# A change to a kernel

A Trainium2 kernel in raw Bass. Each change is traced through the code before it is run; then its result is given, and at the end why.

## The inputs

From the reference program:

~~~python
D_MODEL = 1024
BATCH = 1
SEQ = 512
DEPTH = 1
N_HEADS = 8
N_KV_HEADS = 2
HEAD_DIM = 64
GQA_GROUP = N_HEADS // N_KV_HEADS
ATTN_DIM = N_HEADS * HEAD_DIM
KV_DIM = N_KV_HEADS * HEAD_DIM
WINDOW = 128
ATTN_BLOCK = 128
ROT_DIM = HEAD_DIM // 4
ROPE_THETA = 500000.0
CONV_DIM = D_MODEL // 2
CONV_WIDTH = 3
SPLIT_SIZES = (ATTN_DIM, KV_DIM, KV_DIM, CONV_DIM, CONV_DIM, CONV_DIM, D_MODEL, D_MODEL)
PROJ_WIDTH = sum(SPLIT_SIZES)
SPLIT_POINTS = tuple(int(v) for v in np.cumsum(SPLIT_SIZES)[:-1])
N_GROUPS = 4
EXPERTS_PER_GROUP = 8
N_EXPERTS = N_GROUPS * EXPERTS_PER_GROUP
TOP_K = 2
D_FF_EXPERT = D_MODEL // 4
MOE_BLOCK = 128
NORM_EPS = 1e-6
MASK_VALUE = -1e30
DEPTH_2 = 2
ROPE_DIM = HEAD_DIM // 4
Q_BLOCK = 128
D_FF = 4 * D_MODEL
A_HEADS = 8
A_NOPE = HEAD_DIM - ROPE_DIM
A_KV_RANK = 256
IDX_HEADS = 8
IDX_DIM = 64
TOPK_MAX = 256
B_HEADS = 8
C_HEADS = 16
C_KV_GROUPS = 2
C_HPG = C_HEADS // C_KV_GROUPS
CMP_LEN = 32
CMP_STRIDE = 16
CMP_HIDDEN = 2 * HEAD_DIM
def setup_inputs(seed=0):
    out = dict(first_inputs(seed))
    for name, value in second_inputs(seed + 1).items():
        if name != "x":
            out[name + "_2"] = value
    return out
def setup_inputs(seed=0):
    import zlib
    import numpy as np
    out = dict(_drawn_inputs(seed))
    spreads = {}
    factors = {'q_norm_g': 6.533,
     'k_norm_g': 6.849,
     'attn_sink': 8.0,
     'b_router_group': 7.468,
     'b_router_expert': 4.617,
     'attn_norm_2': 3.842,
     'a_kv_norm_2': 8.0,
     'a_kidx_norm_2': 6.146,
     'c_b_gate_2': 18.426,
     'c_pe_k_2': 134.875,
     'c_pe_v_2': 188.552,
     'final_norm_2': 22.824,
     'mlp_norm_2': 4.717}
    for name, (base, spread) in spreads.items():
        noise = np.random.default_rng([zlib.crc32(name.encode()), seed]).standard_normal(out[name].shape)
        drawn = base * np.exp(spread * noise) if base else spread * noise
        out[name] = __import__('jax').numpy.asarray(drawn.astype(out[name].dtype))
    for name, factor in factors.items():
        out[name] = (out[name] * factor).astype(out[name].dtype)
    return out
~~~

## The kernel

This version passes the check below. Parts that the changes do not touch are left out, as marked.

~~~python
import concourse.bass as bass
from concourse import mybir
from concourse.alu_op_type import AluOpType as ALU
from contextlib import ExitStack
import numpy as np
F32 = mybir.dt.float32
F32R = mybir.dt.float32r
I32 = mybir.dt.int32
ACT = mybir.ActivationFunctionType
X = mybir.AxisListType.X
P = 128
T = 512
NT = T // P
D = 1024
KD = D // P
HD = 64
ROT = 8
EPS = 1e-6
NEG = -1e30
SCALE = HD ** -0.5
E = 32
G = 4
EG = E // G
F_E = 256
SPILL = 7
NB = E + SPILL
TABW = 40
F = 4096
# ... lines 29 to 35 stand in the diff
SLOT = 4096
GELU_C = float((2 / np.pi) ** 0.5)
TAKEN = -3e38
CONST = {}
_at = 0
for _n, _w in (("ident", P), ("before", P), ("upto", T), ("band", 3 * P), ("causal", T), ("cmp", NT * 32),
               ("cmpok", NT), ("cos", NT * ROT), ("sin", NT * ROT), ("iota", E), ("token", NT)):
    CONST[_n] = (_at, _at + _w)
    _at += _w
NCONST = _at
GAINS = {"norm1_g": 0, "norm2_g": 8, "attn0": 16, "mlp0": 24, "attn1": 32, "mlp1": 40}
NORMS = tuple(GAINS)
CONVW, CONVB = 48, 60
PAR = {}
_at = 0
for _n, _w in (("qk_gain", 640), ("router_b", 36), ("final", D), ("sink", 8), ("forget_b", 8), ("ckv_gain", 256),
               ("kidx_gain", 64), ("gate_b", 48), ("router_w", KD * 36), ("cmp_w2", 2 * HD)):
    PAR[_n] = (_at, _at + _w)
    _at += _w
NPAR = _at
def constants():
    c = np.zeros((P, NCONST), np.float32)
    p, j = np.arange(P)[:, None], np.arange(P)[None, :]
    def put(name, a):
        c[:, CONST[name][0]:CONST[name][1]] = a
    put("ident", p == j)
    put("before", p < j)
    put("upto", np.concatenate([p <= j, np.ones((P, T - P), bool)], 1))
    band = np.zeros((P, 3 * P), np.float32)
    band[:, :P] = np.where(j >= p, 0, NEG)
    band[:, 2 * P:] = np.where(j <= p, 0, NEG)
    put("band", band)
    put("causal", np.concatenate([np.zeros((P, T - P)), np.where(j <= p, 0, NEG)], 1))
    t = (np.arange(NT)[None, :] * P + p)
    n = np.arange(32)
    ok = (n[None, None, :] * CMP_STRIDE + CMP_LEN - 1 <= t[:, :, None]) & (n < N_CMP)[None, None, :]
    put("cmp", np.where(ok, 0, NEG).reshape(P, -1))
    put("cmpok", t >= CMP_LEN - 1)
    inv = np.float32(500000.0) ** (-np.arange(0, 2 * ROT, 2, dtype=np.float32) / np.float32(2 * ROT))
    ang = t.astype(np.float32)[:, :, None] * inv.astype(np.float32)[None, None, :]
    put("cos", np.cos(ang).reshape(P, -1))
    put("sin", np.sin(ang).reshape(P, -1))
    put("iota", np.arange(E)[None, :] - 64.0 + 0 * p)
    put("token", t)
    return c
EIGHTHS = 8
UP_JOBS, DOWN_JOBS = NF // EIGHTHS, 2 * NT
def mlp_steps():
    steps, job = [], 0
    order = [("up", 0)]
    for e in range(1, EIGHTHS):
        order += [("up", e), ("down", e - 1)]
    for kind, e in order + [("down", EIGHTHS - 1)]:
        steps.append((kind, e, job))
        job += UP_JOBS if kind == "up" else DOWN_JOBS
    return steps
MLP_STEPS = mlp_steps()
MLP_JOBS = EIGHTHS * (UP_JOBS + DOWN_JOBS)
JOBS, WIDTH = {}, {}
_at = 0
for _n, _w in (("vec", 1),
               ("norm0", KD), ("q", NT), ("kv", NT), ("cc", 4), ("cx", 4), ("cb", 4), ("ga", KD),
               ("turn_q", 5), ("gc", KD), ("turn_o0", 4), ("merge", 2 * KD), ("wo", NT), ("tail1", NT + KD),
               ("logits", 1), ("ranks", 1), ("moe", 5 * NB),
               ("norm2", KD), ("ai", NT), ("ax", NT), ("aq", NT), ("bv", NT), ("turn_small", 4), ("kh", 4), ("vh", NT),
               ("turn_qi", 4), ("forget", 1), ("index", 8 * (NT - 1)), ("bq", 4), ("turn_aq", 4), ("bk", 4),
               ("turn_o1", KD), ("ao", 3 * NT), ("tail3", NT + KD),
               ("mlp0", MLP_JOBS - NT), ("tail4", NT + KD),
               ("nk", 2 * NT), ("nv", 2 * NT), ("nq", 4 * NT), ("turn_nk", 2), ("turn_nq", 8), ("cmp", 9),
               ("turn_o2", KD), ("no", 3 * NT), ("tail5", NT + KD), ("mlp1", MLP_JOBS)):
    JOBS[_n], WIDTH[_n] = _at, _w
    _at += _w
TAIL = {"wo": 1, "ao": 3, "mlp0": 4, "no": 5}
SPLIT_NORMS = (3, 4, 5)
def job(stage, i):
    n = i - WIDTH[stage]
    return JOBS[stage] + i if n < 0 else JOBS[f"tail{TAIL[stage]}"] + (0, 1, 2, 5)[n]
def norm_turn(n, t, half):
    if n in TAIL.values():
        return JOBS[f"tail{n}"] + (3, 6, 8, 10)[t] + half
# ... lines 116 to 196 left out
def build(nc, w, out):
    ctx = ExitStack()
    with ctx:
# ... lines 200 to 207 left out
        def sem(name):
            return ctx.enter_context(nc.semaphore(name))
# ... lines 210 to 244 left out
                got[name] = big[:, at:at + n]
                at += n
            assert at <= BIG, at
            return got
        a1 = carve((("qk", 2560), ("v", 512), ("qT", 2048), ("kT", 512), ("u", 2056), ("conv", 2048),
                    ("ga", 4096), ("gc", 4096)))
        qk = a1["qk"].rearrange("p (t n) -> p t n", t=NT)
        v1 = a1["v"].rearrange("p (t n) -> p t n", t=NT)
        qT1 = a1["qT"].rearrange("p (j n) -> p j n", j=4)
        kT1 = a1["kT"]
        u = a1["u"].rearrange("p (m n) -> p m n", m=4)
        conv = a1["conv"].rearrange("p (m n) -> p m n", m=4)
        ga = a1["ga"].rearrange("p (m n) -> p m n", m=KD)
        gc = a1["gc"].rearrange("p (m n) -> p m n", m=KD)
        attnT = a1["qk"][:, 0:2048].rearrange("p (c n) -> p c n", c=4)
        moe_parts = (("logit", 144), ("w1", 512), ("w2", 512), ("w3", 512), ("oh1", 128), ("oh2", 128), ("asg", 128),
                    ("rank", 128), ("cnt", 32), ("spill", 32), ("incl", 32), ("obase", 32), ("s", 256), ("xg", 2048),
                    ("xT", 2048), ("sg", 512), ("hid", 512), ("hidT", 512), ("y", 2048), ("picked", NT * D))
        a2 = carve(moe_parts)
        a3 = carve((("bv", 2048), ("bqT", 2048), ("bkT", 2048), ("aqT", 2048), ("kiT", 512), ("krT", 512),
                    ("ckvT", 1024), ("wb", 64), ("sel", 1152), ("kh", 2048), ("vh", 2048),
                    ("ncum", 512), ("sp", 96)))
        a4 = carve((("qT", 4096), ("kT2", 1024), ("win", 3072), ("weights", 4096), ("kv", 3072), ("gate", 192),
                    ("kcBD", 64), ("vcBD", 256), ("hid", 512), ("cmpst", 64), ("cmpout", 512)))
        hT_hi = over("hT_hi", [P, KD, T], "hT", 0)
        hT_lo = over("hT_lo", [P, KD, T], "big", 0)
        w_hi = [over(f"w_hi{i}", [P, 2048], "big", 4096 + 2048 * i) for i in range(2)]
        w_lo = [over(f"w_lo{i}", [P, 2048], "big", 8192 + 2048 * i) for i in range(2)]
        hid_hi = [over(f"hid_hi{i}", [P, UP_JOBS, T], *at) for i, at in enumerate((("tok", 0), ("big", 12288)))]
        hid_lo = [over(f"hid_lo{i}", [P, UP_JOBS, T], *at) for i, at in enumerate((("tok", 2048), ("big", 14336)))]
        x_loaded = [sem(f"x_loaded{i}") for i in range(NT)]
        const_loaded = sem("const_loaded")
        params_loaded = sem("params_loaded")
        w_arrived = [sem(f"w_arrived{i}") for i in range(RING)]
        proj_ready = sem("proj_ready")
        proj_evacuated = [sem(f"proj_evacuated{i}") for i in range(2)]
        sumsq_ready = sem("sumsq_ready")
        mean_ready = sem("mean_ready")
        root_ready = sem("root_ready")
        rstd_ready = sem("rstd_ready")
        normed = sem("normed")
        head_mean = sem("head_mean")
        head_root = sem("head_root")
        heads_ready = sem("heads_ready")
        scores_ready = sem("scores_ready")
        masked = sem("masked")
        probs_ready = sem("probs_ready")
        turned = sem("turned")
        turned_copied = sem("turned_copied")
        values_ready = sem("values_ready")
        inverted = sem("inverted")
        factor_ready = sem("factor_ready")
        out_taken = [sem(f"out_taken{i}") for i in range(2)]
        normed_hi = sem("normed_hi")
        normed_lo = sem("normed_lo")
        out_hi = sem("out_hi")
        out_lo = sem("out_lo")
        weight_hi = sem("weight_hi")
        weight_lo = sem("weight_lo")
        squared = sem("squared")
        hidden_hi = sem("hidden_hi")
        hidden_lo = sem("hidden_lo")
        logits_shifted = sem("logits_shifted")
        logits_exp = sem("logits_exp")
        assigned = sem("assigned")
        slots_ready = sem("slots_ready")
        table_zeroed = sem("table_zeroed")
        zeros_made = sem("zeros_made")
        rows_stored = sem("rows_stored")
        scattered = sem("scattered")
        table_loaded = sem("table_loaded")
        gathered = [sem(f"gathered{i}") for i in range(2)]
        gu_ready = sem("gu_ready")
        gu_taken = sem("gu_taken")
        silu_ready = sem("silu_ready")
        y_written = [sem(f"y_written{i}") for i in range(2)]
        picked = [sem(f"picked{i}") for i in range(NT)]
        combined = sem("combined")
        forget_z = sem("forget_z")
        forget_ln = sem("forget_ln")
# ... lines 325 to 331 stand in the diff
        merged = sem("merged")
        gu_arrived = [sem(f"gu_arrived{i}") for i in range(2)]
        dn_arrived = [sem(f"dn_arrived{i}") for i in range(2)]
        hidden_part = sem("hidden_part")
        latent_zeroed = sem("latent_zeroed")
        latent_weights = sem("latent_weights")
        cmp_zeroed = sem("cmp_zeroed")
        cmp_added = sem("cmp_added")
        dve_chain = sem("dve_chain")
        act_chain = sem("act_chain")
        block = ctx.enter_context(nc.Block())
        items = []
        band, causal = cst("band"), cst("causal")
        for j in range(4):
            for g in range(2):
                for t in range(NT):
                    lo, hi = max(0, t - 1), min(NT - 1, t + 1)
                    n = (hi - lo + 1) * P
                    items.append(dict(kind="band", head=4 * g + j, t=t, n=n, blocks=list(range(lo, hi + 1)),
                                      mask=band[:, (lo - t + 1) * P:(lo - t + 1) * P + n],
                                      scores=[(qT1[64 * g:64 * g + 64, j, t * P:(t + 1) * P],
                                               kT1[64 * g:64 * g + 64, lo * P:lo * P + n])],
                                      values=v1[:, :, 64 * g:64 * g + 64]))
        n_band = len(items)
        bv = a3["bv"].rearrange("p (t n) -> p t n", t=NT)
        bqT = a3["bqT"].rearrange("p (j n) -> p j n", j=4)
        bkT = a3["bkT"].rearrange("p (j n) -> p j n", j=4)
        aqT = a3["aqT"].rearrange("p (j n) -> p j n", j=4)
        qiT = bqT
        ckvT = a3["ckvT"].rearrange("p (m n) -> p m n", m=2)
        ckv = a3["sel"][:, 0:1024].rearrange("p (t n) -> p t n", t=NT)
        khT = a3["kh"].rearrange("p (j n) -> p j n", j=4)
        vh = a3["vh"].rearrange("p (t n) -> p t n", t=NT)
        wuv = a3["aqT"][:, 1024:2048].rearrange("p (m n) -> p m n", m=2)
        ncum = a3["ncum"]
        wb = a3["wb"].rearrange("p (t n) -> p t n", t=NT)
        sel = {1: a3["sel"][:, 0:256], 2: a3["sel"][:, 256:640], 3: a3["sel"][:, 640:1152]}
        def cmask(t):
            return causal[:, T - (t + 1) * P:T]
        for h in range(8):
            for t in range(NT):
                r = 64 * (h % 2)
                n = (t + 1) * P
                items.append(dict(kind="fox", head=8 + h, t=t, n=n, blocks=list(range(t + 1)), mask=cmask(t),
                                  scores=[(bqT[r:r + 64, h // 2, t * P:(t + 1) * P], bkT[r:r + 64, h // 2, 0:n]),
                                          (ident[:, h:h + 1].broadcast_to([P, P]), ncum[:, 0:n])],
                                  values=bv[:, :, 64 * h:64 * h + 64]))
        for h in range(8):
            for t in range(NT):
                r = 64 * (h % 2)
                n = (t + 1) * P
                items.append(dict(kind="latent", head=h, t=t, n=n, blocks=list(range(t + 1)),
                                  mask=cmask(t) if t == 0 else sel[t],
                                  scores=[(aqT[r:r + 64, h // 2, t * P:(t + 1) * P], khT[r:r + 64, h // 2, 0:n])],
                                  values=vh[:, :, 64 * h:64 * h + 64]))
        first_fox, first_nsa = n_band, n_band + 16 * NT
        qT2 = a4["qT"].rearrange("p (j n) -> p j n", j=8)
        kv2 = a4["kv"].rearrange("p (t n) -> p t n", t=NT)
        kT2 = a4["kT2"].rearrange("p (s n) -> p s n", s=2)
        win = a4["win"].rearrange("p (s g n) -> p s g n", s=2, g=3)
        gate2 = a4["gate"].rearrange("p (t n) -> p t n", t=NT)
        kcBD, vcBD, cmpout = a4["kcBD"], a4["vcBD"], a4["cmpout"]
        chid = a4["hid"].rearrange("p (s n) -> p s n", s=8)
        cmpmask = cst("cmp").rearrange("p (t n) -> p t n", t=NT)
        cmpok = cst("cmpok")
        cmpst = a4["cmpst"].rearrange("p (i n) -> p i n", n=8)
        pair_at, cmp_items = {}, []
        def pair_items(h, branch):
            g, j = h // 8, h % 8
            for t in range(NT):
                n = (t + 1) * P
                pair_at[h, branch, t] = len(items)
                items.append(dict(kind="pair", head=h, branch=branch, t=t, n=n, blocks=list(range(t + 1)), mask=cmask(t),
                                  nth=len(pair_at), gate=gate2[:, t, h * 3 + 1 + branch:h * 3 + 2 + branch],
                                  scores=[(qT2[64 * g:64 * g + 64, j, t * P:(t + 1) * P],
                                           kT2[64 * g:64 * g + 64, branch, 0:n])],
                                  values=kv2[:, :, 64 * g + (640 if branch else 384):64 * g + (704 if branch else 448)]))
        def cmp_item(c, t):
            cmp_items.append(len(items))
            items.append(dict(kind="cmp", c=c, t=t, n=256, blocks=[0, 1], index=len(cmp_items) - 1))
# ... lines 412 to 451 left out
        def cpart(k):
            return a4["hid"][:, 128 * k:128 * k + 128]
# ... lines 454 to 674 left out
        def _(pe):
# ... lines 676 to 839 left out
            def conv_gates(step):
                for c in range(2 if step == 2 else 0):
# ... lines 842 to 963 left out
            def further_keys(step):
                if step == 2:
# ... lines 966 to 991 left out
            def compress(step):
                if step == CMP_TURN:
# ... lines 994 to 998 left out
                elif step == CMP_FIRST:
# ... lines 1000 to 1009 left out
                elif step == CMP_SECOND:
# ... lines 1011 to 1023 left out
                elif step == first_cmp - first_nsa:
# ... lines 1025 to 1031 left out
        def _(act):
            chain = [0]
            def link(ins):
                chain[0] += 1
                ins.then_inc(act_chain, 1)
                act.wait_ge(act_chain, chain[0])
            def A(o, i, f, **kw):
                return nc.scalar.activation(o, i, f, **kw)
# ... lines 1040 to 1042 left out
            def norm_tile(n, t):
# ... lines 1044 to 1047 left out
                elif n == 2:
# ... lines 1049 to 1055 left out
                if n < len(NORMS):
                    act.wait_ge(rstd_ready, nth)
                    A(tok[:, t, :], x[:, t, :], ACT.Copy, scale=rstd[:, c]).then_inc(normed, 1)
# ... lines 1059 to 1074 left out
            def attention(first, count, meanwhile=None):
                for i in range(first, first + count + 2):
# ... lines 1077 to 1085 left out
                    if i < first + count:
# ... lines 1087 to 1092 left out
                        if it["kind"] == "cmp":
                            A(PR[i % 3][:, 0:256], S[i % 2][:, 0:256], ACT.Exp).then_inc(probs_ready, 1)
                        else:
                            if it["kind"] == "band":
                                A(esink[:, i:i + 1], prm("sink")[:, it["head"]:it["head"] + 1], ACT.Exp,
                                  bias=negm[:, i:i + 1])
                            A(PR[i % 3][:, 0:it["n"]], S[i % 2][:, 0:it["n"]], ACT.Exp, bias=negm[:, i:i + 1],
                              scale=-1.0, accum_out=sums[:, i:i + 1]).then_inc(probs_ready, 1)
# ... lines 1101 to 1122 left out
            def mlp(l):
                for kind, e, first in MLP_STEPS:
                    for half in range(2):
# ... lines 1126 to 1134 left out
                        elif e == EIGHTHS - 1 and half:
# ... lines 1136 to 1154 left out
            for m in range(KD):
                evac(JOBS["ga"] + m, ga[:, m, :], f=ACT.Sigmoid)
            for j in range(5):
                evac(JOBS["turn_q"] + j, qT1[:, j, :] if j < 4 else kT1)
            def conv_gates(step):
                for m in range(KD if step == 2 else 0):
                    evac(JOBS["gc"] + m, gc[:, m, :], f=ACT.Sigmoid)
# ... lines 1162 to 1167 left out
            A(gexp, gexp, ACT.Exp).then_inc(logits_exp, 1)
            A(pexp, pexp, ACT.Exp).then_inc(logits_exp, 1)
# ... lines 1170 to 1188 left out
            def expert_block(p, i, last=False):
# ... lines 1190 to 1196 left out
                A(sg[:, p, :], psS[p][:, 0:F_E], ACT.Sigmoid).then_inc(silu_ready, 1)
# ... lines 1198 to 1202 left out
                    outputs(p, i, 0)
                    store(p, i, 0)
            moe_pairs(act, expert_block)
            norm(2)
            for t in range(NT):
                n = JOBS["ax"] + t
                product(act, n)
                if t == 0:
                    act.wait_ge(latent_zeroed, 3)
                o = bank(n)
                A(ckv[:, t, :], o[:, 0:256], ACT.Copy)
                A(krd[:, t, 0:2 * ROT], o[:, 256:272], ACT.Copy)
                A(kid[:, t, 0:HD], o[:, 272:336], ACT.Copy)
                A(wb[:, t, :], o[:, 336:352], ACT.Copy).then_inc(proj_evacuated[n % 2], 1)
            act.wait_ge(head_mean, 2)
            A(qss[:, 0:8], qss[:, 0:8], ACT.Sqrt).then_inc(head_root, 1)
            act.wait_ge(forget_z, 1)
            link(A(sp_part(1), sp_part(0), ACT.Abs))
            link(A(sp_part(1), sp_part(1), ACT.Exp, scale=-1.0))
            A(sp_part(1), sp_part(1), ACT.Ln, bias=1.0).then_inc(forget_ln, 1)
            for t in range(NT):
                evac(JOBS["bv"] + t, bv[:, t, :])
            evac(JOBS["turn_small"], kiT)
            evac(JOBS["turn_small"] + 1, krT)
            for m in range(2):
                evac(JOBS["turn_small"] + 2 + m, ckvT[:, m, :])
            for t in range(NT):
                evac(JOBS["vh"] + t, vh[:, t, :])
            for j in range(4):
                evac(JOBS["turn_qi"] + j, qiT[:, j, :])
            n = JOBS["forget"]
            product(act, n)
            A(ncum[0:8, :], bank(n)[0:8, :], ACT.Copy).then_inc(proj_evacuated[n % 2], 1)
            for c in range(8 * (NT - 1)):
                if c >= 2:
                    act.wait_ge(relu_used, c - 1)
                n = (c // 8 + 2) * P
                evac(JOBS["index"] + c, S[c % 2][:, 0:n], n, ACT.Relu)
            for m in range(4):
                evac(JOBS["bq"] + m, bqT[:, m, :], scale=SCALE)
            for j in range(4):
                evac(JOBS["turn_aq"] + j, aqT[:, j, :])
            evac(JOBS["bk"], bkT[:, 0, :])
            def further_keys(step):
                for m in range(1, 4) if step == 2 else ():
                    evac(JOBS["bk"] + m, bkT[:, m, :])
            attention(first_fox, first_nsa - first_fox, further_keys)
            out_projection(1, "ao")
            mlp(0)
            for half in range(2):
                for t in range(NT):
                    evac(JOBS["nk"] + NT * half + t, kv2[:, t, 256 * half:256 * (half + 1)], 256)
                then_split(SPLIT_AT["nk"] + half)
            for half in range(2):
                for t in range(NT):
                    n = JOBS["nv"] + NT * half + t
                    if half == 0:
                        evac(n, kv2[:, t, 512:664], 152)
                    else:
                        product(act, n)
                        A(kv2[:, t, 664:768], bank(n)[:, 0:104], ACT.Copy)
                        A(gate2[:, t, :], bank(n)[:, 104:152], ACT.Copy).then_inc(proj_evacuated[n % 2], 1)
                then_split(SPLIT_AT["nv"] + half)
            for c in range(2):
                then_split(SPLIT_AT["nq0"] + c)
            act.wait_ge(gate_ready, 1)
            A(a4["gate"], a4["gate"], ACT.Sigmoid).then_inc(gate_ready, 1)
            for c in range(2):
                evac(JOBS["turn_nk"] + c, kT2[:, c, :])
            for j in range(8):
                evac(JOBS["turn_nq"] + j, qT2[:, j, :])
            def compress(step):
                if step == CMP_TURN:
                    for g in range(2):
                        shifted(JOBS["cmp"] + g, win[:, 0, g, :], lambda o, i: A(o, i, ACT.Copy), act)
                elif step == CMP_TURN + 2:
                    n = JOBS["cmp"] + 4
                    product(act, n)
                    act.wait_ge(cmp_zeroed, 4)
                    for s in range(2):
# ... lines 1283 to 1291 stand in the diff
                    A(kcBD[0:HD, 0:32], bank(n)[0:HD, 0:32], ACT.Copy)
                    A(kcBD[HD:P, 32:64], bank(n)[HD:P, 0:32], ACT.Copy).then_inc(proj_evacuated[n % 2], 1)
            attention(first_nsa, n_items - first_nsa, compress)
            out_projection(2, "no")
            mlp(1)
        @block.vector
        def _(dve):
            chain = [0]
            def link(ins):
                chain[0] += 1
                ins.then_inc(dve_chain, 1)
                dve.wait_ge(dve_chain, chain[0])
            def tt(o, a, b, op):
                return nc.vector.tensor_tensor(o, a, b, op)
            def ts(o, a, s1, s2=None, op0=ALU.mult, op1=None):
                if op1 is None:
                    return nc.vector.tensor_scalar(o, a, s1, None, op0)
                return nc.vector.tensor_scalar(o, a, s1, s2, op0, op1)
            def evac_to(n):
                product(dve, n)
                return bank(n)
            def norm_scale(n, t):
                c, nth = slice(NT * n + t, NT * n + t + 1), NT * n + t + 1
                dve.wait_ge(sumsq_ready, nth)
                ts(ss[:, c], ss[:, c], 1.0 / D, EPS, ALU.mult, ALU.add).then_inc(mean_ready, 1)
                dve.wait_ge(root_ready, nth)
                nc.vector.reciprocal(rstd[:, c], rstd[:, c]).then_inc(rstd_ready, 1)
            def norm_whole(n, t):
                g = GAINS[NORMS[n]]
                for half in range(2):
                    m = norm_turn(n, t, half)
                    if n in SPLIT_NORMS and 2 * t + half >= 6:
                        dve.wait_ge(normed_lo, 2 * NT * SPLIT_NORMS.index(n) + 2 * t + half - 5)
                    dst = turned_whole(t, half) if n in SPLIT_NORMS else hT[:, 4 * half:4 * half + 4, t * P:(t + 1) * P]
                    gain = vec[:, g + 4 * half:g + 4 * half + 4].unsqueeze(2).broadcast_to([P, 4, P])
                    tt(dst, evac_to(m).rearrange("p (k n) -> p k n", k=4), gain, ALU.mult).then_inc(proj_evacuated[m % 2], 1)
            def norm_low(n, t):
                for half in range(2):
                    dve.wait_ge(normed_hi, 2 * NT * SPLIT_NORMS.index(n) + 2 * t + half + 1)
                    to = (slice(None), slice(4 * half, 4 * half + 4), slice(t * P, (t + 1) * P))
                    tt(hT_lo[to], turned_whole(t, half), hT_hi[to].bitcast(F32), ALU.subtract).then_inc(normed_lo, 1)
            def norm(n, add=None):
                for t in range(NT):
                    if add:
                        add(t)
                    if t >= 2 and n < len(NORMS):
                        norm_whole(n, t - 2)
                    norm_scale(n, t)
                    if n == len(NORMS):
                        dve.wait_ge(rstd_ready, NT * n + t + 1)
                        nc.vector.scalar_tensor_tensor(out=tok[:, t, :], in0=x[:, t, :], scalar=rstd[:, NT * n + t:NT * n + t + 1],
                                                       in1=prm("final"), op0=ALU.mult, op1=ALU.mult).then_inc(final_ready, 1)
                if n < len(NORMS):
                    for t in (NT - 2, NT - 1):
                        norm_whole(n, t)
                        if n in SPLIT_NORMS:
                            norm_low(n, t - 2)
                    if n in SPLIT_NORMS:
                        for t in (NT - 2, NT - 1):
                            norm_low(n, t)
            def add_to_x(stage, i, t, c0, c1):
                n = job(stage, i)
                xs = x[:, t, c0:c1]
                tt(xs, evac_to(n)[:, 0:c1 - c0], xs, ALU.add).then_inc(proj_evacuated[n % 2], 1)
            def rope(view, heads, temps, signal=None):
                x1, x2 = view[:, :, :, 0:ROT], view[:, :, :, ROT:2 * ROT]
                shape = [P, NT, heads, ROT]
                n = NT * heads * ROT
                t1, t2, t3, t4 = (temps[:, k * n:(k + 1) * n].rearrange("p (t h c) -> p t h c", t=NT, h=heads)
                                  for k in range(4))
                c, s = cos4.unsqueeze(2).broadcast_to(shape), sin4.unsqueeze(2).broadcast_to(shape)
                tt(t1, x1, c, ALU.mult)
                tt(t2, x2, s, ALU.mult)
                tt(t3, x2, c, ALU.mult)
                link(tt(t4, x1, s, ALU.mult))
                tt(x1, t1, t2, ALU.subtract)
                if signal is None:
                    link(tt(x2, t3, t4, ALU.add))
                else:
                    tt(x2, t3, t4, ALU.add).then_inc(signal, 1)
            def attention(first, count, meanwhile=None):
                for i in range(first, first + count + 3):
                    if i < first + count:
# ... lines 1375 to 1385 left out
                        else:
                            floor = negsink[:, it["head"]:it["head"] + 1] if it["kind"] == "band" else 3e38
                            nc.vector.tensor_tensor_reduce(
                                out=S[i % 2][:, 0:it["n"]], in0=psS[i % 2][:, 0:it["n"]], in1=it["mask"], scale=-1.0,
# ... lines 1390 to 1401 left out
            def factor(k):
# ... lines 1403 to 1405 left out
                if it["kind"] == "cmp":
                    st = cmpst[:, it["index"], :]
                    link(nc.vector.tensor_reduce(st, PR[k % 3][:, 0:256].rearrange("p (j n) -> p j n", j=8), X, ALU.add))
                    link(nc.vector.reciprocal(st, st))
# ... lines 1410 to 1414 left out
                elif it["kind"] == "pair":
                    nc.vector.reciprocal(f, total).then_inc(inverted, 1)
                else:
                    if it["kind"] == "band":
                        link(tt(total, total, esink[:, k:k + 1], ALU.add))
                    nc.vector.reciprocal(f, total).then_inc(factor_ready, 1)
# ... lines 1421 to 1426 left out
            def finish(k):
# ... lines 1428 to 1431 left out
                if it["kind"] == "cmp":
                    st = cmpst[:, it["index"], :]
                    heads = tok[:, t, :].rearrange("p (g j d) -> p j g d", g=2, d=HD)[:, 4 * it["c"]:4 * it["c"] + 4, :, :]
                    scale = st.unsqueeze(2).broadcast_to([P, 8, HD])
                    if it["c"]:
                        tt(heads, o[:, :].rearrange("p (j g d) -> p j g d", j=4, g=2),
                           scale.rearrange("p (j g) d -> p j g d", g=2), ALU.mult).then_inc(out_taken[k % 2], 1)
# ... lines 1439 to 1441 left out
                    tt(cmpout.rearrange("p (j d) -> p j d", d=HD), o[:, :].rearrange("p (j d) -> p j d", d=HD),
                       scale, ALU.mult).then_inc(out_taken[k % 2], 1)
# ... lines 1444 to 1454 left out
                else:
                    ts(dst, o[:, 0:HD], f).then_inc(out_taken[k % 2], 1)
# ... lines 1457 to 1467 left out
            def mlp(l):
                for kind, e, first in MLP_STEPS:
                    for half in range(2):
# ... lines 1471 to 1478 left out
                        elif e == EIGHTHS - 1 and half:
# ... lines 1480 to 1502 left out
            ts(qss[:, 0:40], qss[:, 0:40], 1.0 / HD, EPS, ALU.mult, ALU.add).then_inc(head_mean, 1)
# ... lines 1504 to 1509 left out
            for m in range(4):
                cw = [vec[:, CONVW + 4 * j + m:CONVW + 4 * j + m + 1] for j in range(3)]
                cb = vec[:, CONVB + m:CONVB + m + 1]
                link(ts(conv[:, m, :], u[:, m, 0:T], cw[0], cb, ALU.mult, ALU.add))
# ... lines 1514 to 1520 left out
            link(nc.vector.reciprocal(qss[:, 0:40], qss[:, 0:40]))
            link(ts(qss3[:, :, 0:8], qss3[:, :, 0:8], SCALE))
            link(tt(qk4, qk4, qss[:, 0:40].unsqueeze(2).broadcast_to([P, 40, HD]), ALU.mult))
            dve.wait_ge(params_loaded, PARAM_LOADS * 16)
            link(ts(negsink, prm("sink"), -1.0))
# ... lines 1526 to 1566 left out
            link(ts(g16, hot_g, -1.0, -NEG, ALU.add, ALU.mult))
# ... lines 1568 to 1570 left out
            link(ts(work, oh[0], NEG))
# ... lines 1572 to 1578 left out
            link(ts(pick, pexp, 1.0, None, ALU.add))
            link(tt(den, den, pick, ALU.mult))
            link(nc.vector.reciprocal(g12[:, 0, :], den))
# ... lines 1582 to 1589 left out
            def over(dst, src, tmp, strict):
                op = ALU.is_gt if strict else ALU.is_ge
                link(ts(dst, src, float(P), None, op))
                for k in (2, 3):
                    link(ts(tmp, src, float(k * P), None, op))
# ... lines 1595 to 1600 left out
            link(ts(obase, obase, float(E - 1), None, ALU.add))
# ... lines 1602 to 1614 left out
            link(ts(ek, ek, 64.0, None, ALU.add))
# ... lines 1616 to 1618 left out
            link(ts(tmp, q, 0.0, None, ALU.is_gt))
# ... lines 1620 to 1629 left out
            link(ts(number, iota[:, 0:SPILL], 64.0, None, ALU.add))
# ... lines 1631 to 1633 left out
            link(ts(which, which, float(E - 1), None, ALU.min))
# ... lines 1635 to 1671 left out
            link(ts(qss[:, 0:4], qss[:, 0:4], 1.0 / 256, EPS, ALU.mult, ALU.add))
            kid1 = kid[:, :, 0:HD]
            sq1 = sq[:, 0:256].rearrange("p (t n) -> p t n", t=NT)
            link(tt(sq1, kid1, kid1, ALU.mult))
            link(nc.vector.tensor_reduce(qss[:, 4:8], sq1, X, ALU.add))
            ts(qss[:, 4:8], qss[:, 4:8], 1.0 / HD, EPS, ALU.mult, ALU.add).then_inc(head_mean, 1)
            tt(sp_part(0).rearrange("p (t n) -> p t n", t=NT), wb[:, :, 8:16],
               prm("forget_b").unsqueeze(1).broadcast_to([P, NT, 8]), ALU.add).then_inc(forget_z, 1)
            link(ts(wb[:, :, 0:8], wb[:, :, 0:8], 8 ** -0.5 * 64 ** -0.5))
            dve.wait_ge(head_root, 2)
            link(nc.vector.reciprocal(qss[:, 0:8], qss[:, 0:8]))
            link(tt(ckv, ckv, qss[:, 0:4].unsqueeze(2).broadcast_to([P, NT, 256]), ALU.mult))
            link(tt(ckv, ckv, prm("ckv_gain").unsqueeze(1).broadcast_to([P, NT, 256]), ALU.mult))
            link(tt(kid1, kid1, qss[:, 4:8].unsqueeze(2).broadcast_to([P, NT, HD]), ALU.mult))
            link(tt(kid1, kid1, prm("kidx_gain").unsqueeze(1).broadcast_to([P, NT, HD]), ALU.mult))
            rope(kid1.unsqueeze(2), 1, temps)
            rope(krd[:, :, 0:HD].unsqueeze(2), 1, temps)
            nc.vector.tensor_copy(kid[:, :, HD:P], kid1)
            nc.vector.tensor_copy(krd[:, :, HD:HD + 2 * ROT], krd[:, :, 0:2 * ROT])
            for t in range(NT):
                n = JOBS["aq"] + t
                ts(tok[:, t, 0:512], evac_to(n)[:, :], SCALE).then_inc(proj_evacuated[n % 2], 1)
            copied_all(dve, "ai", NT)
            rope(tok[:, :, 512:1024].rearrange("p t (h d) -> p t h d", d=HD), 8, temps)
            copied_all(dve, "aq", NT)
            rope(tok[:, :, 0:512].rearrange("p t (h d) -> p t h d", d=HD), 8, temps)
            dve.wait_ge(forget_ln, 1)
            link(ts(sp_part(0), sp_part(0), -1.0, 0.0, ALU.mult, ALU.max))
            tt(sp_part(2), sp_part(0), sp_part(1), ALU.add).then_inc(heads_ready, 1)
            for j in range(4):
                n = JOBS["kh"] + j
                tt(khT[:, j, :], evac_to(n)[:, :], krT, ALU.add).then_inc(proj_evacuated[n % 2], 1)
            for c in range(8 * (NT - 1)):
                t, h = c // 8 + 1, c % 8
                copied(dve, JOBS["index"] + c)
                if c >= 1:
                    dve.wait_ge(relu_used, c)
                nc.vector.scalar_tensor_tensor(out=sel[t], in0=S[c % 2][:, 0:(t + 1) * P], scalar=wb[:, t, h:h + 1],
                                               in1=cmask(t) if h == 0 else sel[t], op0=ALU.mult, op1=ALU.add)\
                    .then_inc(relu_used, 1)
            dve.wait_ge(relu_used, 8 * (NT - 1))
            top8 = small[:, 288:296]
            def take(t, n):
                if n % 2 == 0:
                    link(nc.vector.max(top8, sel[t]))
                else:
                    link(nc.vector.match_replace(sel[t], top8, sel[t], TAKEN))
                if n == KEEP // 4 - 1:
                    link(ts(sel[t], sel[t], 0.7 * TAKEN, NEG, ALU.is_gt, ALU.mult))
            for t in range(1, NT - 1):
                for n in range(KEEP // 4):
                    take(t, n)
            attention(first_fox, first_nsa - first_fox,
                      lambda i: take(NT - 1, i) if i < KEEP // 4 else None)
            out_projection(1, "ao")
            mlp(0)
            copied_all(dve, "nv", 2 * NT)
            tt(gate2, gate2, prm("gate_b").unsqueeze(1).broadcast_to([P, NT, 48]), ALU.add).then_inc(gate_ready, 1)
            temps = scr.rearrange("p a n -> p (a n)")
            copied_all(dve, "nk", 2 * NT)
            for col in (0, 256, 512):
                rope(kv2[:, :, col:col + P].rearrange("p t (h d) -> p t h d", d=HD), 2, temps,
                     heads_ready if col == 512 else None)
            for c in range(4):
                for t in range(NT):
                    n = JOBS["nq"] + NT * c + t
                    ts(tok[:, t, :].rearrange("p (j g d) -> p j g d", g=2, d=HD)[:, 4 * (c % 2):4 * (c % 2) + 4, c // 2, :],
                       evac_to(n)[:, 0:256].rearrange("p (j d) -> p j d", d=HD), SCALE).then_inc(proj_evacuated[n % 2], 1)
                if c % 2 == 1:
                    copied_all(dve, "nq", NT * (c + 1))
                    dve.wait_ge(heads_ready, 3 + c // 2)
                    rope(tok.rearrange("p t (j g d) -> p t j g d", g=2, d=HD)[:, :, :, c // 2, :], 8, temps, heads_ready)
            def compress(step):
                if step == CMP_TURN - 1:
                    for g in range(2):
                        shifted(JOBS["cmp"] + 2 + g, win[:, 1, g, :], nc.vector.tensor_copy, dve)
                elif step == CMP_FIRST + 3:
                    dve.wait_ge(cmp_zeroed, 4)
                    for s in range(2):
                        n = JOBS["cmp"] + 5 + s
                        o = evac_to(n)
                        nc.vector.tensor_copy(small[:, 304 + s:305 + s], o[:, 2 * N_CMP:2 * N_CMP + 1])
# ... lines 1754 to 1768 stand in the diff
                    o = evac_to(n)
                    for q in range(4):
                        last = nc.vector.tensor_copy(vcBD[32 * q:32 * q + 32, HD * q:HD * q + HD],
                                                     o[32 * q:32 * q + 32, HD * (q % 2):HD * (q % 2) + HD])
                    last.then_inc(proj_evacuated[n % 2], 1)
            dve.wait_ge(gate_ready, 2)
            attention(first_nsa, n_items - first_nsa, compress)
            out_projection(2, "no")
            mlp(1)
_INS = ["x", "norm1_g", "w_in", "q_norm_g", "k_norm_g", "attn_sink", "conv_w", "conv_b", "w_attn_proj", "w_conv_proj",
        "w_out", "norm2_g", "w_router_group", "b_router_group", "w_router_expert", "b_router_expert", "w_gate_e",
        "w_up_e", "w_down_e", "attn_norm_2", "mlp_norm_2", "mlp_w1_2", "mlp_w2_2", "ab_w_in_2", "ab_b_forget_2",
        "a_kv_norm_2", "a_w_uk_2", "a_w_uv_2", "a_kidx_norm_2", "ab_w_out_2", "c_w_in_2", "c_b_gate_2", "c_pe_k_2",
        "c_pe_v_2", "c_cmp_k_w1_2", "c_cmp_k_w2_2", "c_cmp_v_w1_2", "c_cmp_v_w2_2", "c_w_out_2", "final_norm_2"]
def kernel(**inputs):
    import numpy as _np
    import concourse.bacc as _bacc
    from concourse import mybir as _mybir
    from concourse.bass_utils import run_bass_kernel_spmd as _run
    nc = _bacc.Bacc("TRN2", target_bir_lowering=False, num_devices=1)
    arrays, w = {}, {}
    for name in _INS:
        a = _np.ascontiguousarray(inputs[name])
        arrays[f"in_{name}"] = a
        w[name] = nc.dram_tensor(f"in_{name}", a.shape, _mybir.dt.float32, kind="ExternalInput").ap()
    arrays["in_constants"] = constants()
    w["constants"] = nc.dram_tensor("in_constants", (P, NCONST), _mybir.dt.float32, kind="ExternalInput").ap()
    out = nc.dram_tensor("out_x", (1, T, D), _mybir.dt.float32, kind="ExternalOutput").ap()
    build(nc, w, out)
    r = _run(nc, [arrays], core_ids=[0])
    return r.results[0]["out_x"]
~~~

## The check

Each version is built for the chip and then run in the instruction-level simulator with its race detector on. The run must end, and the outputs must be finite and agree with the reference within bounds. A version can fail by a data race, a semaphore race, a deadlock, NaN or inf, wrong values, a read of memory that it has not written, or a refusal by the build. The simulator fills memory that was never written with NaN and refuses most reads of bytes that still belong to an earlier tile. The race detector takes semaphore waits and drains, with what follows from them, as order. Queue order serves between TensorE's matmuls and transposes, except in the row-tile case below; on another engine it does not order a compute instruction's write after an earlier compute instruction's read, whatever the distance. It also counts as data races, when nothing orders them, two engines on one PSUM bank and 32-partition quadrant, reads included; two matmuls from different row tiles of one tiling mode into one bank and quadrant; and two Pool instructions in which different Q7 cores both read or both write the same 16 partitions, the cores being counted from each operand's start partition. A wait on an engine's compute instruction covers its earlier compute instructions. Most reads of SBUF or PSUM bytes last written under another tensor's name are refused, padding included.

## Change 1, to the kernel above

~~~diff
--- before.py
+++ after.py
@@ -29,7 +29,7 @@
 NF = F // P
 N_CMP = 31
 CMP_LEN, CMP_STRIDE = 32, 16
-CMP_TURN, CMP_FIRST, CMP_SECOND = 2, 12, 32
+CMP_TURN, CMP_FIRST, CMP_SECOND = 2, 12, 36
 KEEP = 128
 RING = 3
 BIG = 18900
@@ -325,7 +325,7 @@
         relu_used = sem("relu_used")
         gate_ready = sem("gate_ready")
         gelu_in = sem("gelu_in")
-        gelu_sig = sem("gelu_sig")
+        gelu_exp = sem("gelu_exp")
         gelu_out = sem("gelu_out")
         final_ready = sem("final_ready")
         stored = sem("stored")
@@ -1283,9 +1283,9 @@
                         A(win[0:HD, s, 2, 0:CMP_LEN], bank(n)[0:HD, s * P:s * P + CMP_LEN], ACT.Copy)
                         ins = A(win[HD:P, s, 2, 0:CMP_LEN - 1], bank(n)[HD:P, s * P + 1:s * P + CMP_LEN], ACT.Copy)
                     ins.then_inc(proj_evacuated[n % 2], 1)
-                elif step == CMP_FIRST + 6:
+                elif step == CMP_FIRST + 8:
                     act.wait_ge(gelu_in, 1)
-                    A(cpart(2), cpart(1), ACT.Sigmoid, scale=2 * GELU_C).then_inc(gelu_sig, 1)
+                    A(cpart(2), cpart(1), ACT.Exp, scale=-2 * GELU_C).then_inc(gelu_exp, 1)
                 elif step == CMP_SECOND + 2:
                     n = JOBS["cmp"] + 7
                     product(act, n)
@@ -1754,15 +1754,19 @@
                         nc.vector.tensor_copy(chid[:, s, :].rearrange("p (g n) -> p g n", g=2)[:, :, 0:N_CMP],
                                               o[:, 0:2 * N_CMP].rearrange("p (g n) -> p g n", g=2))\
                             .then_inc(proj_evacuated[n % 2], 1)
+                elif step == CMP_FIRST + 5:
                     copied_all(dve, "cmp", 7)
                     for s in range(2):
                         windows = chid[:, s, :].rearrange("p (g n) -> p g n", g=2)[:, :, 0:N_CMP]
                         link(ts(windows, windows, small[:, 304 + s:305 + s], None, ALU.add))
+                elif step == CMP_FIRST + 7:
                     link(tt(cpart(1), cpart(0), cpart(0), ALU.mult))
                     link(ts(cpart(1), cpart(1), 0.044715, 1.0, ALU.mult, ALU.add))
                     tt(cpart(1), cpart(1), cpart(0), ALU.mult).then_inc(gelu_in, 1)
-                elif step == CMP_FIRST + 9:
-                    dve.wait_ge(gelu_sig, 1)
+                elif step == CMP_FIRST + 10:
+                    dve.wait_ge(gelu_exp, 1)
+                    link(ts(cpart(2), cpart(2), 3e38, 1.0, ALU.min, ALU.add))
+                    link(nc.vector.reciprocal(cpart(2), cpart(2)))
                     tt(cpart(3), cpart(2), cpart(0), ALU.mult).then_inc(gelu_out, 1)
                 elif step == CMP_SECOND + 2:
                     n = JOBS["cmp"] + 8
~~~

### Trace

1. Hunks in order.
 - `CMP_SECOND` goes from 32 to 36, which moves the second compression product on PE and its evacuations (ACT and DVE, now step 38).
 - `gelu_sig` is renamed `gelu_exp`. It is one semaphore, and the count of semaphores is unchanged.
 - ACT's step moves from `CMP_FIRST + 6` = 18 to `CMP_FIRST + 8` = 20. `Sigmoid` with scale `2 * GELU_C` becomes `Exp` with scale `-2 * GELU_C`, on `cpart(1)` to `cpart(2)`.
 - DVE's former step 15 is split. Step 15 keeps the copies out of PSUM, step 17 adds the bias, and step 19 forms the cubic and increments `gelu_in`.
 - DVE's last part moves from step 21 to `CMP_FIRST + 10` = 22, and gains a clamped add of one and a reciprocal, both on `cpart(2)`.

2. Buffers. `cpart(k)` is `a4["hid"][:, 128 * k:128 * k + 128]`, so k = 0..3 covers columns 0..511 of the 512 columns carved. `chid` views the same storage as 8 groups of 64, and groups 0 and 1 form `cpart(0)`. No tensor name is new and no space is added.

3. Do all branches run? On DVE the steps are 1, 15, 17, 19, 22 and 38, all different, so no `elif` hides another. On ACT they are 2, 4, 20 and 38. On PE they are 2, 12, 36 and `first_cmp - first_nsa`. The last number is set in left-out lines. If it were 36, its branch would be skipped. If it were smaller, the first compressed item would precede its keys. The printed lines do not decide this, so no fault can be placed there. Each `pair_items` call adds four items, and the total number of pair items is large (16 heads by 2 branches by 4 tiles would be 128), so a later place is well possible.

4. Step 15 to step 17. DVE writes `small[:, 304 + s:305 + s]` first and then `chid[:, s, ...]`, for s = 0 and 1, with jobs `cmp`+5 and `cmp`+6. Each second copy carries `.then_inc(proj_evacuated[n % 2], 1)`. Step 17 starts with `copied_all(dve, "cmp", 7)`, which by its name and argument covers jobs 0..6, the two evacuations included. Its body is left out, but the call and its argument are unchanged. The Trainium skill's VectorE page says that the pipeline flush does not make a same-engine read after write safe and that a semaphore does. The wait moved together with the reads it protects, so the pointer scalars and `windows` are read after completion.

5. Does the moved wait admit a different increment? Job 7 belongs to the second product, whose input is `cpart(3)` or derived from it, finished only at `gelu_out`. That increment comes at DVE step 22, five steps after the wait. Jobs 7 and 8 therefore cannot supply the counts awaited at step 17, and the attention loop's printed increments use other semaphores.

6. Can something overwrite `small[:, 304:306]` between steps 15 and 17? The printed user of nearby columns is `top8`, at 288:296, taken in the previous attention call. That range ends eight columns before 304. The DVE work in the intervening steps is partly left out. Its printed destinations are `S`, `sums`, `f`, `cmpst`, `cmpout` and `tok`, so no conflicting write is visible.

7. Step 17 to step 19. Each bias add is wrapped in `link`, which increments `dve_chain` and waits for the new count. Step 19 reads `cpart(0)` after both waits. `cpart(1)` is produced by a linked `tt`, then a linked `ts`, then a final `tt` that increments `gelu_in`. The operations match the old ones, padding columns 31 and 63 of each half included. The old cubic and sigmoid also read all 128 columns, so the set of bytes read from `cpart(0)` has not grown. Their zeroing lies behind `dve.wait_ge(cmp_zeroed, 4)` at step 15, with the zeroing itself left out.

8. ACT step 20. It waits `gelu_in` ≥ 1, which DVE issues at step 19, then writes `cpart(2)` and increments `gelu_exp`. Could this close a cycle? DVE at step 19 deals with items up to 19 and has no printed need for an ACT result from step 20 or later. ACT at step 20 needs masks up to item 20. If its `compress` call follows that item, DVE reaches step 20 after step 19 without needing `gelu_exp`. DVE asks for `gelu_exp` only at step 22, two trips after ACT provides it. PE needs `gelu_out` from step 36, fourteen trips later. The waits point forward in a consistent order.

9. Step 22 on DVE. `dve.wait_ge(gelu_exp, 1)` orders both the read of ACT's output and the in-place write over it. The `ts` is linked, the in-place reciprocal is linked, and then `tt(cpart(3), cpart(2), cpart(0), ALU.mult)` increments `gelu_out`. Every read of `cpart(2)` after a write has a wait between. ACT does not touch `cpart(2)` again in printed lines. All operands are fp32 in SBUF with the same start partition, and both tensor inputs of the `tt` start in quadrant 0.

10. Arithmetic. With z = x(1 + 0.044715x²), the old factor is the sigmoid of 2cz. The new one is 1/(1 + exp(−2cz)), which is equal to it, and the sign is right. For z = 0, exp gives 1, the sum is 2 and the factor is 0.5. For large positive z, exp gives 0 and the factor is 1.

11. Does large negative z fail? Inputs `c_pe_k_2` and `c_pe_v_2` are multiplied by 134.875 and 188.552, so this is a real question. At x = −11, z is about −70.5 and the exponent about 112, past the fp32 range near 88.7, so exp may give infinity. The next operation is `ts(cpart(2), cpart(2), 3e38, 1.0, ALU.min, ALU.add)`. The minimum comes first and leaves 3e38, adding 1 keeps it finite, and the reciprocal is about 3.3e-39. Times x this is effectively 0, flushed or not, and agrees with the gelu tail. No 0 times infinity arises. An infinity may exist transiently in `cpart(2)`; the stated check asks for finite outputs, so this is a residual risk only.

12. Exp accuracy. The skill's ScalarE page gives exp a 400 ULP budget, around 2e-5 relative, and sigmoid 40. The effect on the factor is at most of that size, small for a compressed branch behind a gate.

13. The later second product. ACT and DVE evacuate jobs 7 and 8 at step 38, two steps after PE's 36, the same spacing as 32 and 34. `kcBD` and `vcBD` are written there. Their consumers sit at `first_cmp`, already named as unseen in step 3.

14. Weighing. No certain or possible race, cycle or illegal operand follows from printed lines. The riskiest new access is the in-place rewrite of ACT's `cpart(2)`, closed by `dve.wait_ge(gelu_exp, 1)` and the two `link` calls, with overflow closed by `ALU.min`. What remains is the unseen place of the first compressed item and a transient infinity. The forecast is that the version passes.

Verdict before the run: it passes the check (chance of passing: 84 in 100).

### Result

The version produced NaN or inf.

~~~text
NonfiniteError: dt.float32@big_53_set+16000:[[18900, 128], [1, 128]]_acted has 293 nonfinite elements, 1.788330078125%
~~~

## Trying a fix

Step 11 computed this overflow but dismissed it. `big_53_set+16000`, width 128, is `cpart(1)`, the `Exp` input at step 20; `_acted` likely marks its result, with 293 of 16384 elements nonfinite. `ALU.min` acts only afterwards, so z needs a floor before `gelu_in`.

~~~diff
--- before.py
+++ after.py
@@ -1763,5 +1763,6 @@
                     link(tt(cpart(1), cpart(0), cpart(0), ALU.mult))
                     link(ts(cpart(1), cpart(1), 0.044715, 1.0, ALU.mult, ALU.add))
-                    tt(cpart(1), cpart(1), cpart(0), ALU.mult).then_inc(gelu_in, 1)
+                    link(tt(cpart(1), cpart(1), cpart(0), ALU.mult))
+                    ts(cpart(1), cpart(1), -50.0, None, ALU.max).then_inc(gelu_in, 1)
                 elif step == CMP_FIRST + 10:
                     dve.wait_ge(gelu_exp, 1)
~~~

With z at least -50, the exponent is at most about 79.8 and Exp about 4.5e34, finite; the factor is then near 2e-35, so the gelu tail stays effectively zero. The product is linked before the in-place floor, and `gelu_in` now rides on the floor. No space or semaphore is added. The later `ALU.min` is harmless. The remaining risk is a fault at step 36 or 38, hidden by the early stop, since the place of `first_cmp` is unseen. Chance of passing: 88 in 100.

The patched version passed the check.

The pass confirms that a floor of -50 on z before `Exp` removes the nonfinite result and that steps 36 and 38 bring no further failure in the simulator; the patched version was not run on a chip. The patch cures the overflow, adds one DVE operation, the floor, and one `link` on the product before it, and gives up nothing of the change. `ALU.min` stays although 4.5e34 never reaches its 3e38. No further place to mend shows in the printed lines.

## Why change 1 failed

The deciding rule is that the check rejects a nonfinite activation result, not only a nonfinite final output. It comes from the failure list, which names "NaN or inf" without limiting it, and from the message. Before the change `ACT.Sigmoid` kept the result between 0 and 1 for any z.

By the code's arithmetic the minimum would turn infinity into 3e38 and leave a negligible product, so likely only the checker objects; the chip case was not run.

The trace in hindsight. Step 11 reached the cause and dismissed it. Its exponent for x = -11 was right, but "the stated check asks for finite outputs" read only half of the stated terms: the list of failures names NaN or inf as well. The order that step 9 relies on, `dve.wait_ge(gelu_exp, 1)` before the minimum, holds, and it shows that the minimum at step 22 comes only after the exp result has been written.

The factors 134.875 and 188.552 made large inputs a live concern, though they did not by themselves prove a value below about -10.1, where the overflow starts. Step 14 then called the overflow "closed by `ALU.min`", which closed only its effect on later arithmetic. Step 10 tested zero and large positive z; the dangerous side was the negative one, left to step 11. The patched version keeps the steps of the change, adds the wait of one `link`, and bounds z before `gelu_in` lets the `Exp` run.

To carry over. When a bounded function such as sigmoid is rebuilt from exp, check over the whole input range that the exponent stays below overflow, and bound it from above before the activation where it may not, because a checker that tests intermediate results sees the infinity before any later clamp.
